# A change to a kernel

A Trainium2 kernel in Tile. Each change is traced through the code before it is run; then its result is given, and at the end why.

## The inputs

From the reference program:

~~~python
D_MODEL = 1024
BATCH = 1
SEQ = 2048
DEPTH = 1
D_MIX = 2 * D_MODEL
D_ATT = D_MIX // 2
D_MLSTM = D_MIX - D_ATT
ATT_HEADS = 8
ATT_HEAD_DIM = D_ATT // ATT_HEADS
DILATED_PATTERNS = ((128, 1), (512, 4), (2048, 16))
MLSTM_HEADS = 4
MLSTM_HEAD_DIM = D_MLSTM // MLSTM_HEADS
QKV_BLOCK = 4
CONV_WIDTH = 4
MLSTM_CHUNK = 64
NORM_EPS = 1e-6
D_IN = 4 * D_ATT + 3 * D_MLSTM
kernel_name = "hybrid_dilated_attn_mlstm_block"
_drawn_inputs = setup_inputs
def setup_inputs(seed: int = 0) -> dict:
    key = jax.random.key(seed)
    ks = jax.random.split(key, 14)
    f32 = jnp.float32
    nrm = lambda k, shape, scale: jax.random.normal(k, shape, f32) * scale
    nblk = D_MLSTM // QKV_BLOCK
    return {
        "x": nrm(ks[0], (BATCH, SEQ, D_MODEL), 1.0),
        "norm_g": 1.0 + nrm(ks[1], (DEPTH, D_MODEL), 0.02),
        "w_in": nrm(ks[2], (DEPTH, D_MODEL, D_IN), D_MODEL ** -0.5),
        "conv_w": nrm(ks[3], (DEPTH, CONV_WIDTH, D_MLSTM), CONV_WIDTH ** -0.5),
        "conv_b": nrm(ks[4], (DEPTH, D_MLSTM), 0.02),
        "w_qm": nrm(ks[5], (DEPTH, nblk, QKV_BLOCK, QKV_BLOCK), QKV_BLOCK ** -0.5),
        "w_km": nrm(ks[6], (DEPTH, nblk, QKV_BLOCK, QKV_BLOCK), QKV_BLOCK ** -0.5),
        "w_vm": nrm(ks[7], (DEPTH, nblk, QKV_BLOCK, QKV_BLOCK), QKV_BLOCK ** -0.5),
        "w_if": nrm(ks[8], (DEPTH, 3 * D_MLSTM, 2 * MLSTM_HEADS), (3 * D_MLSTM) ** -0.5),
        "b_i": nrm(ks[9], (DEPTH, MLSTM_HEADS), 0.1),
        "b_f": jnp.linspace(3.0, 6.0, MLSTM_HEADS, dtype=f32)[None] + nrm(ks[10], (DEPTH, MLSTM_HEADS), 0.1),
        "hn_g": 1.0 + nrm(ks[11], (DEPTH, D_MLSTM), 0.02),
        "w_out": nrm(ks[12], (DEPTH, D_MIX, D_MODEL), D_MIX ** -0.5),
        "final_g": 1.0 + nrm(ks[13], (D_MODEL,), 0.02),
    }
def setup_inputs(seed=0):
    import zlib
    import numpy as np
    out = dict(_drawn_inputs(seed))
    spreads = {}
    factors = {'norm_g': 2.957, 'conv_b': 4.993, 'b_i': 200.0, 'hn_g': 67.446, 'final_g': 20.414}
    for name, (base, spread) in spreads.items():
        noise = np.random.default_rng([zlib.crc32(name.encode()), seed]).standard_normal(out[name].shape)
        drawn = base * np.exp(spread * noise) if base else spread * noise
        out[name] = __import__('jax').numpy.asarray(drawn.astype(out[name].dtype))
    for name, factor in factors.items():
        out[name] = (out[name] * factor).astype(out[name].dtype)
    return out
~~~

## The kernel

This version passes the check below. Parts that the changes do not touch are left out, as marked.

~~~python
import math
from contextlib import ExitStack
import concourse.bass as bass
import concourse.tile as tile
from concourse import mybir
from concourse._compat import with_exitstack
F32 = mybir.dt.float32
F32R = mybir.dt.float32r
BF16 = mybir.dt.bfloat16
AF = mybir.ActivationFunctionType
ALU = mybir.AluOpType
PSUM = bass.MemoryType.PSUM
DRAM = bass.MemoryType.DRAM
T = 2048
D = 1024
KT = D // 128
AH = 8
MH = 4
NB = T // 128
EPS = 1e-6
BIG = 1e30
@with_exitstack
# ... lines 23 to 40 left out
):
    nc = tc.nc
    f = lambda ap: ap.bitcast(F32)
    const = ctx.enter_context(tc.tile_pool(name="const", bufs=1))
    dram = ctx.enter_context(tc.tile_pool(name="dram", bufs=1, space=DRAM))
    def dtile(name, shape):
        return dram.tile(shape, F32, name=name)
# ... lines 48 to 64 left out
    sc = const.tile([128, 160], F32, name="sc")
    nc.scalar.dma_start(sc, shape_c)
    ng = const.tile([128, KT], F32, name="ng")
# ... lines 68 to 70 left out
    def rsqrt(pool, v, n):
        y = pool.tile([128, n], F32, name=f"rs_y{n}", bufs=2)
        t = pool.tile([128, n], F32, name=f"rs_t{n}", bufs=2)
        yi = y.bitcast(mybir.dt.int32)
        nc.vector.tensor_scalar(yi, v.bitcast(mybir.dt.int32), 1, None, op0=ALU.logical_shift_right)
        nc.vector.tensor_scalar(yi, yi, -1.0, float(0x5F3759DF), op0=ALU.mult, op1=ALU.add)
        for c in (3.0, 12.0, 768.0):
# ... lines 78 to 85 left out
    def split(hi, lo, raw):
        nc.scalar.activation(hi, raw, AF.Copy)
        nc.vector.tensor_tensor(lo, raw, f(hi), ALU.subtract)
    hg = const.tile([128, KT], F32, name="hg")
    halo = const.tile([128, KT, 3], F32, name="halo")
    bif = const.tile([64, 2], F32, name="bif")
    gcol = const.tile([128, 3, 64], F32, name="gcol")
    decb = const.tile([128, 64], F32, name="decb")
    ph = ExitStack()
    wpool = ph.enter_context(tc.tile_pool(name="wpool", bufs=1))
    hx = ExitStack()
    hpool = hx.enter_context(tc.tile_pool(name="hpool", bufs=1))
    ps1 = hx.enter_context(tc.tile_pool(name="ps1", bufs=1, space=PSUM))
    px = ExitStack()
    xpool = px.enter_context(tc.tile_pool(name="xpool", bufs=1, side="right"))
    G = xpool.tile([128, KT, 128], F32, name="G")
    Wv = xpool.tile([128, KT, 128], F32, name="Wv")
    weff = xpool.tile([128, 2, KT, 32], F32, name="weff")
    cw = xpool.tile([128, KT, 4], F32, name="cw")
    cb = xpool.tile([128, KT], F32, name="cb")
    def scratch(tag, bufs=1):
        return xpool.tile([128, 512], F32, name=tag, bufs=bufs)
    def aux():
        return ps1.tile([128, 512], F32, name="aux")
    def htile(m, part, dtype=F32R):
        return hpool.tile([128, 4, 512], dtype, name=f"h{m}{part}")
    A_OPS = {2: ("21", 1, "22"), 4: ("22", 0, None), 1: ("11", 1, "22"), 3: ("11", 0, None),
             5: ("11", 1, "12"), 6: ("21", -1, "11"), 7: ("12", -1, "22")}
    B_OPS = {2: ("11", 0, None), 4: ("21", -1, "11"), 1: ("11", 1, "22"), 3: ("12", -1, "22"),
             5: ("22", 0, None), 6: ("11", 1, "12"), 7: ("21", 1, "22")}
    ORDER = (2, 4, 1, 3, 5, 6, 7)
    H = {}
    def build(hi, lo, s, a, sign, b, eng=nc.vector):
        if sign:
            eng.tensor_tensor(s, a, b, ALU.add if sign > 0 else ALU.subtract)
        else:
            s = a
        split(hi, lo, s)
    def norm_first():
# ... lines 125 to 127 left out
        def load_x(g):
            for i in range(4):
                if i % 2 == 0:
                    two = htile((3, 7)[g], "hl"[i // 2], F32).rearrange("p (b a) c -> p b (a c)", b=2)
                r0 = g * 512 + i * 128
                nc.sync.dma_start(two[:, i % 2], x[r0:r0 + 128, :])
                xt.append(two[:, i % 2])
        def squares(g):
            ss = xpool.tile([128, 4], F32, name=f"sx{g}")
            for i in range(4):
                jk = scratch("xc", 2).bitcast(BF16)
                nc.scalar.activation(jk, xt[4 * g + i], AF.Square, accum_out=ss[:, i:i + 1])
            return ss
        def inverse(ss):
            nc.vector.tensor_scalar(ss, ss, 1.0 / D, EPS, op0=ALU.mult, op1=ALU.add)
            return rsqrt(xpool, ss, 4)
        def scale(g, rs, n):
            for i in range(4):
                xs = xt[4 * g + i][:, n * 512:(n + 1) * 512]
                nc.vector.tensor_scalar(xs, xs, rs[:, i:i + 1], None, op0=ALU.mult)
        def flips(g, n):
            for k in range(4 * n, 4 * n + 4):
                ps = aux() if k % 2 else ps1.tile([128, 512], F32, name="gate")
                for i in range(4):
                    nc.tensor.transpose(ps[:, i * 128:(i + 1) * 128], xt[g * 4 + i][:, k * 128:(k + 1) * 128], ident)
                yield k % 4, ps, ng[:, k:k + 1]
        def flip_to(raw, g, n):
            for k, ps, gain in flips(g, n):
                nc.scalar.activation(raw[:, k], ps, AF.Copy, scale=gain)
        def combine(m, ks=range(4), eng=nc.gpsimd):
            a, sign, b = B_OPS[m]
            if m not in H:
                H[m] = (htile(m, "h"), htile(m, "l"))
            hi, lo = H[m]
            for k in ks:
                build(hi[:, k], lo[:, k], scratch("th", 2), hw[a][:, k], sign, hw[b][:, k] if b else None, eng)
# ... lines 164 to 186 left out
        hw["22"] = wpool.tile([128, 2, 1027], F32, name="o1", bufs=2).rearrange(
# ... lines 188 to 200 left out
    def norm_later():
        raw_tag = {"11": "vm", "21": "qm", "12": "y"}
        for b in range(4):
            raw = {}
            for g in range(2):
                r0 = 1024 + g * 512 + b * 128
                xh = [scratch("xc", 2) for _ in range(2)]
                ss = xpool.tile([128, 2], F32, name="ss2", bufs=2)
# ... lines 209 to 212 left out
                v1 = xpool.tile([128, 1], F32, name="ss1", bufs=2)
# ... lines 214 to 219 left out
                for i in range(2):
# ... lines 221 to 224 left out
                    raw[n] = ps1.tile([128, 512], F32, name="gate") if n == "22" else scratch(raw_tag[n])
# ... lines 226 to 239 left out
    def h_reload():
# ... lines 241 to 243 left out
        def load(n):
            if n < len(todo):
                m, k = todo[n]
                got[n] = scratch(tags[n % 5], 2 if n % 5 in (0, 3) else 1)
                nc.sync.dma_start(got[n], s_d[m - 1, k])
# ... lines 249 to 259 left out
    def prep_weights():
# ... lines 261 to 272 left out
        nc.vector.tensor_tensor(prod, a.rearrange("p (i g d) -> p i g d", g=8, d=4),
                                wm[:, 0:16, None, :].to_broadcast([128, 16, 8, 4]), ALU.mult)
        nc.vector.tensor_reduce(dots.rearrange("p i e g -> p (i e) g"), prod, axis=mybir.AxisListType.X, op=ALU.add)
        nc.vector.tensor_tensor(both, dots[:, 0], dots[:, 1], ALU.add)
        nc.vector.tensor_scalar(weff[:, 0, :, 0:8], both, 0.5, None, op0=ALU.mult)
        nc.vector.tensor_tensor(prod[:, 0:8], b[:, 0:256].rearrange("p (e g d) -> p e g d", g=8, d=4),
                                wm[:, 16:24, None, :].to_broadcast([128, 8, 8, 4]), ALU.mult)
        nc.vector.tensor_reduce(weff[:, 1, :, 0:8], prod[:, 0:8], axis=mybir.AxisListType.X, op=ALU.add)
        prod = y[:, 256:384].rearrange("p (e c d) -> p e c d", c=4, d=4)
        nc.vector.tensor_tensor(prod, b[:, 256:384].rearrange("p (e c d) -> p e c d", c=4, d=4),
                                wm[:, 0:8, None, :].to_broadcast([128, 8, 4, 4]), ALU.mult)
        nc.vector.tensor_reduce(g4, prod, axis=mybir.AxisListType.X, op=ALU.add)
        nc.vector.tensor_scalar(g4, g4, 1.0 / 64.0, None, op0=ALU.mult)
        nc.vector.tensor_tensor(G.rearrange("p e (n c) -> p e n c", c=4), g4[:, :, None, :].to_broadcast([128, KT, 32, 4]), bk, ALU.mult)
# ... lines 287 to 291 left out
    QUAD = {"q": 0, "k": 2, "v": 4, "z": 6, "x": 8, "o": 10, "m": 12}
    Wraw = {}
    Wop = {}
    O = {}
    def load_raw(st, blocks=("21", "22", "11", "12")):
        hf, kind, j = st
        for n in blocks:
            t = wpool.tile([128, 4, 256], F32, name=f"w{n}")
            nc.sync.dma_start(t, w_in[QUAD[kind] + j, int(n[1]) - 1, int(n[0]) - 1].rearrange("p (k c) -> p k c", k=4))
            Wraw[n] = t
    def w_build(m):
        a, sign, b = A_OPS[m]
        hi = wpool.tile([128, 4, 256], F32R, name="whi", bufs=3)
        lo = wpool.tile([128, 4, 256], F32R, name="wlo", bufs=3)
        s = wpool.tile([128, 4, 256], F32, name="ws") if sign else None
        build(hi, lo, s, Wraw[a], sign, Wraw[b] if b else None)
        return hi, lo
    PS = {}
    def mm(out, lhsT, rhs, start, stop):
        nc.tensor.matmul(out, lhsT, rhs, start=start, stop=stop, skip_group_check=True)
    def product(st, m):
        kind = st[1]
        if m in (2, 1, 3, 5):
            PS[m] = ps1.tile([128, 2, 512], F32, name="pb", bufs=2)
        elif m == 4:
            PS[m] = ps1.tile([128, 2, 512], F32, name="pa")
# ... lines 318 to 339 left out
    def new_out(st, c):
        hf, kind, j = st
        o = wpool.tile([128, 2, 1027], F32, name=f"o{c}", bufs=1 + c)
        O[st, c] = o
        if kind == "x":
            for i in range(2):
                if hf == 0:
                    nc.vector.memset(o[:, i, 0:3], 0.0)
                else:
                    nc.vector.tensor_copy(o[:, i, 0:3], halo[:, 4 * j + 2 * c + i, :])
    def view(st, c, g):
        o = O[st, c]
        if st[1] in "vo":
            return o.rearrange("p a b -> p (a b)")[:, g * 1024:(g + 1) * 1024].rearrange("p (a b) -> p a b", a=2)
        if st[1] == "k":
            return o[:, :, 3:].rearrange("p a (r q) -> p a r q", r=4)[:, :, :, g * 128:(g + 1) * 128]
        return o[:, :, 3 + g * 512:3 + (g + 1) * 512]
    def evac(st, m):
        def order(ps):
            return ps.rearrange("p a (j r) -> p a r j", r=4) if st[1] == "k" else ps
        def cp(dst, ps):
            nc.scalar.activation(dst, order(ps), AF.Copy)
        def tt(dst, ps, sign, src, op=ALU.add):
            ps = order(ps)
            if sign < 0:
                nc.vector.tensor_tensor(dst, src, ps, ALU.subtract)
            else:
                nc.vector.tensor_tensor(dst, ps, src, op)
# ... lines 368 to 384 left out
    def residues(t):
        return t.rearrange("p (r q) -> p r q", r=4)
    def chunks(t, e, c, n):
        return t[c:c + n, e // 4, :, e % 4 * 128:e % 4 * 128 + 128].rearrange("c p t -> p c t")
    def silu2(dst, th, src):
        nc.scalar.activation(th, src, AF.Tanh, scale=0.5)
        nc.vector.scalar_tensor_tensor(dst, th, 1.0, src, op0=ALU.add, op1=ALU.mult)
    def post(st, c):
# ... lines 393 to 426 left out
        else:
            if hf == 0:
                nc.vector.tensor_copy(halo[:, e0:e0 + 2, :], o[:, :, 1024:1027])
            for i in range(2):
# ... lines 431 to 466 left out
                if first:
                    PS["g"] = ps1.tile([128, 512], F32, name="gate")
# ... lines 469 to 550 left out
    def q_load(d, g):
        nc.sync.dma_start(f(qt)[:, g], q_d[d["h"]][:, g * 512:(g + 1) * 512])
    def k_load(pool, h):
        d = {"h": h, "k": pool.tile([128, T], F32R, name="k"), "bl": pool.tile([128, 1024], F32, name="bl")}
        bl = d["bl"]
        nc.sync.dma_start(f(d["k"]), k_d[h])
        nc.sync.dma_start(bl[:, 256:768], alibi_c[h][:, 256:768])
        nc.sync.dma_start(bl[:, 768:1024], alibi_c[h][:, 0:256])
        nc.gpsimd.tensor_copy(bl[:, 0:256].rearrange("p (b r j) -> p b r j", b=2, r=4),
                              bl[:, 768:1024].rearrange("p (b j r) -> p b r j", b=2, r=4))
        return d
    def qk_split(d, g):
        qr = d["qr", g] = by_r[-1]
        c = -1.0 / math.sqrt(128.0)
        hi, lo = qhi[:, g % 2], qt[:, g]
        nc.scalar.activation(hi, f(lo), AF.Copy, scale=c)
        nc.vector.scalar_tensor_tensor(lo, f(lo), c, f(hi), op0=ALU.mult, op1=ALU.subtract)
        for i, t in enumerate((hi, lo)):
            nc.gpsimd.tensor_copy(residues(qr[:, i, g % 2]), t.rearrange("p (j r) -> p r j", r=4))
        hi, lo = (residues(d[n])[:, :, g * 128:(g + 1) * 128] for n in ("kh", "k"))
        nc.scalar.activation(hi, f(lo), AF.Copy)
        nc.vector.tensor_tensor(lo, f(lo), f(hi), ALU.subtract)
# ... lines 573 to 578 left out
    def build_to(n):
        while built[0] < min(n, len(stream)):
            st, m = stream[built[0]]
            Wop[st, m] = w_build(m)
            built[0] += 1
            if m == 7 and built[0] > 7 or built[0] == 7:
                if built[0] < len(stream):
                    load_raw(stream[built[0]][0])
    def run_post(n):
        while n and todo:
            try:
                next(todo[0])
                n -= 1
            except StopIteration:
                todo.pop(0)
    KO = ()
    def keep_order(start, engines):
        last = {}
        for ins in nc.cur_bb.bb.instructions[start:]:
            if ins.engine in engines:
                if ins.engine in last:
                    tc.add_manual_dep(ins, last[ins.engine].name, mybir.DependencyInfo(
                        mybir.DependencyClass.NoSync, mybir.DependencyReason.DATA), reason="issue order")
                last[ins.engine] = ins
    nf = norm_first()
    begin = len(nc.cur_bb.bb.instructions)
    reload = h_reload()
    for i, (st, m) in enumerate(stream):
# ... lines 607 to 610 left out
        build_to(i + 3 if i > 3 else 0)
        if i == 7 * len(kinds) - 7:
            next(reload)
        for _ in product(st, m):
            run_post(1 if i > 10 else 0)
        evac(st, m)
        if i == 3:
            keep_order(begin, KO)
        if st == steps[len(kinds) - 1]:
            next(reload)
        if i % 7 == 6:
# ... lines 622 to 624 left out
        if st == steps[-2] and m == ORDER[0]:
# ... lines 626 to 628 left out
            pre = prex.enter_context(tc.tile_pool(name="pre", bufs=1, side="right"))
            qt = pre.tile([128, 4, 512], F32R, name="q")
            qhi = pre.tile([128, 2, 512], F32R, name="qh")
# ... lines 632 to 636 left out
    pm = px.enter_context(tc.tile_pool(name="pm", bufs=2, space=PSUM))
    pq = px.enter_context(tc.tile_pool(name="pq", bufs=2, space=PSUM))
    pt = px.enter_context(tc.tile_pool(name="pt", bufs=2, space=PSUM))
    pu = px.enter_context(tc.tile_pool(name="pu", bufs=2, space=PSUM))
    def head_tiles(at, d):
# ... lines 642 to 644 left out
        for n, shape, bufs in (("vn", [128, 16, 128], 2), ("vc", [128, 16, 128], 2), ("zs", [128, T], 1)):
            d[n] = at.tile(shape, F32, name=n, bufs=bufs)
# ... lines 647 to 654 left out
        d["st"] = at.tile([128, 64], F32, name="st", bufs=2)
        d["oL"] = at.tile([128, T], F32, name="oL", bufs=2)
        d["oR"] = at.tile([128, T], F32, name="oR", bufs=2)
        return d
    def qk(at, d, u):
        R, b = u
        g, r = b // 4, b % 4
        kh, kl, bl, st = d["kh"], d["k"], d["bl"], d["st"]
        ps = pq.tile([128, 512], F32, name="pq")
# ... lines 664 to 673 left out
        def keys(t):
            k = ks(t)
            if n == 128:
                k = k[:, None] if R else k
                k = k.to_broadcast([k.shape[0], 2, *k.shape[2:]])
            return k
        qhr, qlr = (d["qr", g][:, i, g % 2] for i in range(2))
        qh, ql = (t[:, r * 128:(r + 1) * 128] for t in ((qhr, qlr) if R else (qhi[:, g % 2], qt[:, g])))
# ... lines 682 to 685 left out
        s = at.tile([128, 512], F32, name="s", bufs=3)
# ... lines 687 to 691 left out
    def flip(at, d, u, s, n):
        R, b = u
        pp = pt.tile([128, 512], F32, name="pt")
        for i in range(n // 128):
            nc.tensor.transpose(pp[:, i * 128:(i + 1) * 128], s[:, i * 128:(i + 1) * 128], ident)
        p = at.tile([128, 512], F32, name="p", bufs=3)
        if R and n < 384:
            nc.vector.tensor_copy(p[:, :n], pp[:, :n])
        else:
            nc.scalar.activation(p[:, :n], pp[:, :n], AF.Copy)
        return p
    def pv(d, u, p, n):
        R, b = u
        i = b % 4
        if i == 0:
            d["op", R] = pm.tile([128, 512], F32, name="pm")
# ... lines 708 to 719 left out
    def head_stats(at, d):
        h = d["h"]
        ps = pt.tile([128, 512], F32, name="pt")
        nc.tensor.transpose(ps[:64, :128], d["st"], ident)
        sr = at.tile([128, 512], F32, name="s", bufs=3)[:64, :128]
# ... lines 725 to 728 left out
        sL = at.tile([64, 2, 32], F32, name="sL")
        sR = at.tile([64, 2, 32], F32, name="sR")
# ... lines 731 to 736 left out
        w = at.tile([64, 2, 32], F32, name="w")
        m = at.tile([64, 32], F32, name="m")
# ... lines 739 to 748 left out
        wp = at.tile([64, 2, 2, 32], F32R, name="wp")
# ... lines 750 to 753 left out
        wr = d["wr"] = at.tile([8, 1024], F32R, name="wr", bufs=1)
        nc.sync.dma_start(f(wr), wm_d[h].rearrange("a q (b t) -> (a q b) t", b=2))
    def spread(d, n, q):
        pw = pt.tile([128, 512], F32, name="pt")
        nc.tensor.matmul(pw, sel[:, 2 * q + n // 2], d["wr"][:, n % 2 * 512:n % 2 * 512 + 512], start=True, stop=True)
        return residues(pw)
    def head_merge(at, d):
        h = d["h"]
        oL, oR, zs = d["oL"], d["oR"], d["zs"]
# ... lines 763 to 779 left out
    def attention(at):
# ... lines 781 to 786 left out
        D_ = {}
        S_ = {}
        P_ = {}
        for i in range(len(units) + 3):
            if i < len(units):
                h, u = units[i]
                if i == 0:
                    by_r.append(at.tile([128, 2, 2, 512], F32R, name="oL", bufs=2))
                    kh = at.tile([128, T], F32R, name="oR", bufs=2)
# ... lines 796 to 798 left out
                S_[i] = qk(at, D_[h], u)
            if 0 <= i - 2 < len(units):
                h, u = units[i - 2]
                s, n = S_[i - 2]
# ... lines 803 to 806 left out
            if i < len(units):
# ... lines 808 to 815 left out
                if R and b == 11 and h + 1 < AH:
                    head_tiles(at, D_[h + 1])
                    D_[h + 1]["kh"] = (at, ax[0])[h % 2].tile([128, T], F32R, name="kh")
# ... lines 819 to 842 left out
    def mlstm(mp):
        C = mp.tile([128, KT, 257], F32, name="C")
        V = [mp.tile([128, 2, 257], F32, name=f"v{n}") for n in range(2)]
        for v in V:
            nc.gpsimd.memset(v[:, :, 256:257], 1.0)
        L = {}
        SM = {}
        HM = {}
        def load(c, p):
            cs = slice(c * 128, (c + 1) * 128)
            nb = mp.tile([128, 2, 2, 128], F32, name="nb", bufs=2)
# ... lines 854 to 856 left out
            q = mp.tile([128, 4, 128], F32, name="q", bufs=2)
            nc.sync.dma_start(q.rearrange("p e t -> p (e t)"), qm_d[c, p])
            xc = mp.tile([128, 4, 128], F32, name="xc", bufs=2)
# ... lines 860 to 862 left out
            ot = mp.tile([128, 512], F32, name="ot", bufs=2)
            nc.sync.dma_start(ot, o_d[cs, p * 512:(p + 1) * 512])
            L[c, p] = [v, q, xc, nb, ot]
        def prepare(c, p):
            q, nb = L[c, p][1], L[c, p][3]
            E = mp.tile([128, 2, 128], F32, name="E", bufs=2)
            nc.gpsimd.affine_select(E, nb[:, :, 0, :], pattern=[[0, 2], [1, 128]], compare_op=ALU.is_ge,
                                    fill=-BIG, base=0, channel_multiplier=-1)
            qs = mp.tile([128, 4, 128], F32, name="qs", bufs=2)
            if c:
                nc.gpsimd.tensor_tensor(qs.rearrange("p (i e) t -> p i e t", e=2), q.rearrange("p (i e) t -> p i e t", e=2),
                                        nb[:, :, 1, None, :].to_broadcast([128, 2, 2, 128]), ALU.mult)
            L[c, p] += [E, qs]
        def unit(c, p, nxt):
# ... lines 877 to 882 left out
            ps = pt.tile([128, 512], F32, name="pt").rearrange("p (i t) -> p i t", i=4)
# ... lines 884 to 890 left out
            if c < NB - 1:
                ps = pt.tile([128, 512], F32, name="pt").rearrange("p (i t) -> p i t", i=4)
                for i in range(4):
                    nc.tensor.transpose(ps[:, i, :], xc[:, i, :], ident)
                kw = mp.tile([128, 4, 128], F32, name="kw")
# ... lines 896 to 900 left out
            hm = mp.tile([128, 2, 256], F32, name="hm", bufs=4)
            HM[c, p] = hm
            for i in range(2):
                j = (2 * p + i) * 16 + c
                u = pu.tile([128, 512], F32, name="pu")
# ... lines 906 to 915 left out
            for i in range(2):
                j = (2 * p + i) * 16 + c
                for e in range(2):
                    if c < NB - 1:
                        u = pu.tile([128, 512], F32, name="pu")
# ... lines 921 to 929 left out
        def norm(c):
# ... lines 931 to 933 left out
            for p in range(2):
                z = mp.tile([128, 4, 128], F32, name="z", bufs=2)
# ... lines 936 to 940 left out
            for h in range(MH):
                jk = mp.tile([128, 256], BF16, name="jkm", bufs=2)
# ... lines 943 to 947 left out
            nc.vector.tensor_scalar(sm[:, 3, :], sm[:, 3, :], EPS, None, op0=ALU.add)
            rs = rsqrt(mp, sm[:, 3, :], 4)
            nc.vector.tensor_tensor(sm[:, 3, :], rs, sm[:, 1, :], ALU.mult)
            yield
            for h in range(MH):
                hm = hms[h // 2][:, h % 2]
                nc.vector.tensor_scalar(hm, hm, sm[:, 0, h:h + 1], sm[:, 3, h:h + 1], op0=ALU.add, op1=ALU.mult)
            yield
            for p in range(2):
                ps = pt.tile([128, 512], F32, name="pt").rearrange("p (i t) -> p i t", i=4)
                for i in range(4):
                    nc.tensor.transpose(ps[:, i, :], hms[p][:, i // 2, (i % 2) * 128:(i % 2 + 1) * 128], ident)
                nc.vector.tensor_tensor(zs[p], zs[p], ps, ALU.mult)
                yield
                yield
                nc.sync.dma_start(mls_d[c, p], zs[p].rearrange("p e t -> p (e t)"))
        load(0, 0)
        prepare(0, 0)
        tail = None
        for c in range(NB):
            SM[c] = mp.tile([128, 4, MH], F32, name="sm", bufs=2)
            for p in range(2):
                nxt = (c, 1) if p == 0 else (c + 1, 0)
                for n, _ in enumerate(unit(c, p, nxt if nxt[0] < NB else None)):
                    yield
                    if tail and n % 2:
                        if next(tail, "end") == "end":
                            tail = None
                        else:
                            yield
            for _ in tail or ():
                yield
            tail = norm(c)
        for _ in tail:
            yield
    def raw_tile():
        raws[0] += 1
        if raws[1] and raws[0] % 3 == 0:
            return pre.tile([128, 512], F32, name="qh")
        return woB.tile([128, 512], F32, name="wor", bufs=2)
    def att_tiles(b, i):
        if i == 0:
            pool, tag = ((pre, "q"), (ax[0], "qr"), (at, "kh"), (at, "k"))[mixes[0] % 4]
            mixes[0] += 1
            MIX[b] = pool.tile([128, 2, 2, 4, 128], F32R, name=tag)
        t = MIX[b]
        raw = raw_tile().rearrange("p (e t) -> p e t", e=4)
        nc.sync.dma_start(raw, att_d[4 * i:4 * i + 4, :, b * 128:(b + 1) * 128].rearrange("e p t -> p e t"))
        split(t[:, i, 0], t[:, i, 1], raw)
    def load_wo(e):
        pool, tag, bufs = ((at, "vn", 2), (at, "vc", 2), (ax[0], "kh", 1), (pre, "k", 1),
                           (at, "oL", 2), (at, "oR", 2), (at, "vn", 2), (at, "vc", 2))[e]
        t = pool.tile([128, 2, D], F32R, name=tag, bufs=bufs)
        for n in range(2):
            c = slice(n * 512, (n + 1) * 512)
            raw = raw_tile()
            nc.sync.dma_start(raw, w_out[e * 128:(e + 1) * 128, c])
            split(t[:, 0, c], t[:, 1, c], raw)
            yield
        wo[e] = t
    def early():
        raw = {}
        W = {}
        M = {}
        def w_get(n, e):
            raw["w", n, e] = woB.tile([128, 512], F32, name="wor", bufs=2)
            nc.sync.dma_start(raw["w", n, e], w_out[(KT + e) * 128:(KT + e + 1) * 128, n * 512:(n + 1) * 512])
        def w_split(n, e):
            t = W[n, e] = woB.tile([128, 2, 512], F32R, name=f"we{e}")
            split(t[:, 0], t[:, 1], raw.pop(("w", n, e)))
        def m_get(n, b, i):
            raw["m", n, b, i] = woB.tile([128, 512], F32, name="wor", bufs=2)
            nc.sync.dma_start(raw["m", n, b, i], mls_d[b, i])
        def m_split(n, b, i):
            t = M[n, b, i] = woB.tile([128, 2, 4, 128], F32R, name="me", bufs=3)
            split(t[:, 0], t[:, 1], raw.pop(("m", n, b, i)).rearrange("p (e t) -> p e t", e=4))
        def x_get(n, b):
            raw["x", n, b] = woB.tile([128, 512], F32, name="xe", bufs=2)
            nc.sync.dma_start(raw["x", n, b], x[b * 128:(b + 1) * 128, n * 512:(n + 1) * 512])
        seq = [(n, b) for n in range(2) for b in range(NB)]
        late = None
        w_get(0, 0)
        m_get(0, 0, 0)
        w_split(0, 0)
        m_split(0, 0, 0)
        yield 0
        for e in range(1, 8):
            w_get(0, e)
            if e == 4:
                m_get(0, 0, 1)
                w_split(0, e)
                m_split(0, 0, 1)
            else:
                w_split(0, e)
            if e % 2:
                yield 0
        for s, (n, b) in enumerate(seq):
            nxt = seq[s + 1] if s + 1 < len(seq) else None
            swap = nxt and nxt[0] != n
            x_get(n, b)
            acc = pu.tile([128, 512], F32, name="pu")
            for e in range(8):
                i, j = e // 4, e % 4
                w, m = W[n, e], M[n, b, i]
                nc.tensor.matmul(acc, m[:, 0, j], w[:, 0], start=e == 0, stop=False)
                nc.tensor.matmul(acc, m[:, 1, j], w[:, 0], start=False, stop=False)
                nc.tensor.matmul(acc, m[:, 0, j], w[:, 1], start=False, stop=e == 7)
                yield 1
                if e == 0 and late:
                    nc.sync.dma_start(y_d[late[1] * 128:(late[1] + 1) * 128, late[0] * 512:(late[0] + 1) * 512], late[2])
                    late = None
                if swap:
                    if e in (1, 2):
                        w_get(1, e - 1)
                    if e >= 5:
                        w_split(1, e - 5)
                        w_get(1, e - 3)
                elif nxt:
                    if e in (0, 3):
                        m_get(*nxt, e // 3)
                    if e == 4:
                        m_split(*nxt, 0)
            xr = raw.pop(("x", n, b))
            nc.vector.tensor_tensor(xr, xr, acc, ALU.add)
            late = (n, b, xr)
            if swap:
                for e in range(3, 8):
                    w_split(1, e)
                    if e < 6:
                        w_get(1, e + 2)
                    elif e < 8:
                        m_get(*nxt, e - 6)
                    yield 0
                m_split(*nxt, 0)
                m_split(*nxt, 1)
                yield 0
            elif nxt:
                m_split(*nxt, 1)
        nc.sync.dma_start(y_d[late[1] * 128:(late[1] + 1) * 128, late[0] * 512:(late[0] + 1) * 512], late[2])
    def out_acc():
        pool, tag = ((pq, "pq"), (pm, "pm"), (pu, "pu"), (pt, "pt"))[accs[0] // 2 % 4]
        accs[0] += 1
        return pool.tile([128, 512], F32, name=tag)
    def out_mm(pss, b, e, ns=(0, 1)):
        m = MIX[b]
        i, j = e // 4, e % 4
        for n in ns:
            cols = slice(n * 512, (n + 1) * 512)
            nc.tensor.matmul(pss[n], m[:, i, 0, j], wo[e][:, 0, cols], start=e == 0, stop=False)
            nc.tensor.matmul(pss[n], m[:, i, 1, j], wo[e][:, 0, cols], start=False, stop=False)
            nc.tensor.matmul(pss[n], m[:, i, 0, j], wo[e][:, 1, cols], start=False, stop=e == KT - 1)
    def out_fin(pss, b):
        xr = at.tile([128, 2, D], F32, name="zs")[:, 0] if b % 2 == 0 else at.tile([128, D], F32, name="wr")
        nc.sync.dma_start(xr, y_d[b * 128:(b + 1) * 128, :])
        s2 = at.tile([128, 2], F32, name="s2", bufs=2)
        for n in range(2):
            cols = slice(n * 512, (n + 1) * 512)
            nc.vector.tensor_tensor(xr[:, cols], xr[:, cols], pss[n], ALU.add)
            jk = at.tile([128, 512], F32, name="s", bufs=3)
            nc.scalar.activation(jk, xr[:, cols], AF.Square, accum_out=s2[:, n:n + 1])
        out_norm(xr, s2, b)
    def out_norm(xr, s2, b, scaled=None):
        ss = at.tile([128, 1], F32, name="ss", bufs=2)
        nc.vector.tensor_tensor(ss, s2[:, 0:1], s2[:, 1:2], ALU.add)
        nc.vector.tensor_scalar(ss, ss, 1.0 / D, EPS, op0=ALU.mult, op1=ALU.add)
        rs = rsqrt(at, ss, 1)
        for n in range(2):
            cols = slice(n * 512, (n + 1) * 512)
            if n == scaled:
                nc.scalar.activation(xr[:, cols], xr[:, cols], AF.Copy, scale=rs)
            else:
                nc.vector.scalar_tensor_tensor(xr[:, cols], xr[:, cols], rs, fg[n], op0=ALU.mult, op1=ALU.mult)
            nc.sync.dma_start(out[b * 128:(b + 1) * 128, cols], xr[:, cols])
    def out_last(pss, b):
        xr = at.tile([128, 2, D], F32, name="zs")[:, 0] if b % 2 == 0 else at.tile([128, D], F32, name="wr")
        nc.sync.dma_start(xr, y_d[b * 128:(b + 1) * 128, :])
        s2 = at.tile([128, 2], F32, name="s2", bufs=2)
        for n in range(2):
            cols = slice(n * 512, (n + 1) * 512)
            for e in range(KT):
                out_mm(pss, b, e, (n,))
            nc.vector.tensor_tensor(xr[:, cols], xr[:, cols], pss[n], ALU.add)
            jk = at.tile([128, 512], F32, name="s", bufs=3)
            nc.scalar.activation(jk, xr[:, cols], AF.Square, accum_out=s2[:, n:n + 1])
            if n == 0:
                nc.vector.tensor_tensor(xr[:, cols], xr[:, cols], fg[0], ALU.mult)
        out_norm(xr, s2, b, 0)
    MIX = {}
    wo = {}
    mixes = [0]
    accs = [0]
    raws = [0, False]
    acc = {}
    total, done, start, end, lag = 16 * 25, 0, 18, 180, 3
    at = prex.enter_context(tc.tile_pool(name="at", bufs=1, side="right"))
    ax = []
    by_r = []
    sel = at.tile([8, 4, 128], F32R, name="sel")
    nc.vector.tensor_tensor(sel, ident[:8, 0:4, None].to_broadcast([8, 4, 128]),
                            ident[:8, 4:8, None].to_broadcast([8, 4, 128]), ALU.add)
    work = attention(at)
    for i in range(start):
        next(work)
        run_post(1)
    run_post(1000)
    ph.close()
    ax.append(ctx.enter_context(tc.tile_pool(name="ax", bufs=1)))
    by_r.append(ax[0].tile([128, 2, 2, 512], F32R, name="qr"))
    with tc.tile_pool(name="mp", bufs=1) as mp:
        side = mlstm(mp)
        for i in range(start, end):
            next(work)
            while done < total * (i + 1 - start) // (end - start) and next(side, "end") != "end":
                done += 1
        for _ in side:
            pass
        for i in range(lag):
            next(work)
    woB = ctx.enter_context(tc.tile_pool(name="woB", bufs=1))
    extra = early()
    loads = [g for e in range(4) for g in (load_wo(e),)]
    owed = 0.0
    i = end + lag
    for _ in work:
        owed += 2.6 if i < 259 else 2.0
        while owed >= 1.0:
            owed -= 1.0
            if next(extra, 1) == 0:
                owed = 0.0
        if i >= 230 and loads and next(loads[0], "end") == "end":
            loads.pop(0)
        i += 1
    loads += [load_wo(e) for e in range(4, 8)]
    raws[1] = True
    fg = [pool.tile([128, 512], F32, name="bl") for pool in (pre, at)]
    for n in range(2):
        nc.sync.dma_start(fg[n], final_g[:, n * 512:(n + 1) * 512].to_broadcast([128, 512]))
    for _ in extra:
        if loads and next(loads[0], "end") == "end":
            loads.pop(0)
    for g in loads:
        for _ in g:
            pass
    for b in range(4):
        att_tiles(b, 0)
        acc[b] = [out_acc() for _ in range(2)]
        for e in range(4):
            out_mm(acc[b], b, e)
    for b in range(NB):
        if b >= 4:
            att_tiles(b, 0)
            acc[b] = [out_acc() for _ in range(2)]
        att_tiles(b, 1)
        if b == NB - 1:
            out_last(acc[b], b)
            break
        for e in range(4 if b < 4 else 0, KT):
            out_mm(acc[b], b, e)
        out_fin(acc[b], b)
    prex.close()
    px.close()
def _shape_constants():
    import numpy as np
    sc = np.zeros((128, 160), np.float32)
    sc[:, :128] = np.eye(128)
    sc[:, 128:] = np.arange(128)[:, None] // 4 == np.arange(32)[None]
    q = np.arange(128)[:, None]
    dist_l = 128 + q - np.arange(256)[None]
    ok_l = (dist_l >= 0) & (dist_l <= 128)
    col = np.arange(512)[None]
    dist_r = 512 * (3 - col // 128) + 4 * (q - col % 128)
    mult = ((dist_r <= 512).astype(np.int64) + ((q - col) % 4 == 0)) * (dist_r >= 0)
    al = np.zeros((AH, 128, 768), np.float32)
    for h in range(AH):
        slope = 2.0 ** (-8.0 * (h + 1) / AH)
        al[h, :, :256] = np.where(ok_l, slope * dist_l, BIG)
        al[h, :, 256:] = np.where(mult > 0, slope * dist_r - np.log(np.maximum(mult, 1)), BIG)
    return sc, al
def kernel(**inputs):
    import numpy as np
    import concourse.bacc as _bacc
    from concourse.bass_utils import run_bass_kernel_spmd as _run
    a = {k: np.asarray(v) for k, v in inputs.items()}
    c = np.ascontiguousarray
    w = a["w_in"][0].reshape(2, 4, 128, 14, 2, 256).transpose(3, 0, 4, 2, 1, 5)
    wm = np.stack([a[n][0].reshape(KT, 128, 4) for n in ("w_qm", "w_km", "w_vm")])
    wif = a["w_if"][0].reshape(3, KT, 32, 4, 8)
    sc, al = _shape_constants()
    arrays = {
        "x": c(a["x"][0]),
        "norm_g": c(a["norm_g"][0].reshape(KT, 128).T),
        "w_in": c(w.reshape(14, 2, 2, 128, D)),
        "conv_w": c(a["conv_w"][0].reshape(4, KT, 128).transpose(2, 1, 0)),
        "conv_b": c(a["conv_b"][0].reshape(KT, 128).T),
        "w_m": c(wm.transpose(2, 0, 1, 3).reshape(128, 96)),
        "w_km_r": c(np.repeat(a["w_km"][0].reshape(KT, 32, 16), 4, axis=1).transpose(1, 0, 2).reshape(128, 128)),
        "w_if_r": c(np.repeat(wif, 4, axis=2).transpose(2, 0, 1, 4, 3).reshape(128, 768)),
        "b_if": c(np.stack([np.repeat(a["b_i"][0], NB), np.repeat(a["b_f"][0], NB)], axis=1)),
        "hn_g": c(a["hn_g"][0].reshape(KT, 128).T),
        "w_out": c(a["w_out"][0]),
        "final_g": c(a["final_g"][None]),
        "shape_c": sc,
        "alibi_c": al,
    }
    nc = _bacc.Bacc("TRN2", target_bir_lowering=False, num_devices=1)
    args = [nc.dram_tensor(f"in_{n}", v.shape, mybir.dt.from_np(v.dtype), kind="ExternalInput").ap()
            for n, v in arrays.items()]
    args.append(nc.dram_tensor("out_0", (T, D), F32, kind="ExternalOutput").ap())
    with tile.TileContext(nc) as tc:
        kernel_body(tc, *args)
    r = _run(nc, [{f"in_{n}": v for n, v in arrays.items()}], core_ids=[0])
    return r.results[0]["out_0"].reshape(1, T, D)
~~~

## The check

Each version is built for the chip and then run in the instruction-level simulator with its race detector on. The run must end, and the outputs must be finite and agree with the reference within bounds. A version can fail by a data race, a semaphore race, a deadlock, NaN or inf, wrong values, a read of memory that it has not written, or a refusal by the build. The simulator fills memory that was never written with NaN and refuses most reads of bytes that still belong to an earlier tile. Tile gives a tile its slot at its first write; tiles of one tag take their slots in the order in which the code first writes them, while other ready work may be reordered; a deadlock over slots is found when the kernel is built.

## Change 1, to the kernel above

~~~diff
--- before.py
+++ after.py
@@ -1145,6 +1145,7 @@
     sel = at.tile([8, 4, 128], F32R, name="sel")
     nc.vector.tensor_tensor(sel, ident[:8, 0:4, None].to_broadcast([8, 4, 128]),
                             ident[:8, 4:8, None].to_broadcast([8, 4, 128]), ALU.add)
+    begin2 = len(nc.cur_bb.bb.instructions)
     work = attention(at)
     for i in range(start):
         next(work)
@@ -1204,6 +1205,7 @@
         for e in range(4 if b < 4 else 0, KT):
             out_mm(acc[b], b, e)
         out_fin(acc[b], b)
+    keep_order(begin2, (mybir.EngineType.PE, mybir.EngineType.DVE, mybir.EngineType.Activation))
     prex.close()
     px.close()
 def _shape_constants():
~~~

### Trace

1. Hunks.
 - Hunk 1: `begin2 = len(nc.cur_bb.bb.instructions)` is taken after the `sel` add and before `work = attention(at)`. It touches no buffer.
 - Hunk 2: `keep_order(begin2, (PE, DVE, Activation))` runs after the last output block and before `prex.close()`. No tile, bank, tag, shape or index changes. Only NoSync edges are added, over everything from attention to the end.

2. What do the edges do? `last[ins.engine] = ins` runs after `tc.add_manual_dep(ins, last[ins.engine].name, ...)`, so each PE, DVE or ACT instruction gets an edge to the one written before it. The edge points from later to earlier. The only earlier call passes `KO`, which is `()`, so until now nothing was pinned. SP and GpSimd stay free. The three engines must now issue exactly in code order.

3. Can an order equal to code order be unsatisfiable? Plain data edges always point backwards in code, so they close no cycle. Slot waits can point forward: the first write of a new tile waits for every accessor of the old tile, and one such accessor may be written later in the code. The question is whether some tag has more live tiles than `bufs` in code order, with the releasing reader written after the new tile's own reader on a pinned engine.

4. Tag "wor", pool `woB`, `bufs=2`. It is used by `w_get` and `m_get` in `early()`, and by `raw_tile()` in `load_wo` and `att_tiles`. Alone, `early()` keeps at most two raws outstanding: in the prologue `w_get(0, 0)`, `m_get(0, 0, 0)`, then both splits; with `e == 4`, `w_get`, `m_get`, then both splits. That closes within two slots.

5. Interleaving. The loop takes `next(extra, 1)` while `owed >= 1.0`, then for `i >= 230` one `next(loads[0])`. It starts at i = 183. The five prologue `yield 0` each clear `owed`, so they use i = 183 to 187. From i = 188 the count of `yield 1` after k = i-187 trips is floor(2.6k), eight per s.
 - i=230: k=43, 111 yields, s=13, e=6. Only one m raw is outstanding. load_wo(0) takes its n=0 raw as the second slot.
 - i=231: 114 yields, s=14, e=1. One is outstanding; n=1 fits.
 - i=232: 117 yields, s=14, e=4. Two are outstanding, but this `next` ends load_wo(0) without a raw.
 - i=233: 119 yields, s=14, e=6. One is outstanding; load_wo(1) n=0 fits.
 - i=234: 122 yields, s=15, e=1. None is outstanding; n=1 fits.
 - i=235: 124 yields, e=3. `w_get(1, 0)` and `w_get(1, 1)` are outstanding; load_wo(1) ends without a raw.
 - i=236: 127 yields, s=15, e=6.

6. State at i=236. s=15 is (0, 15) and the next entry is (1, 0), so `swap` is true. After the e=5 yield the code ran `w_split(1, e - 5)` = w_split(1,0), then `w_get(1, e - 3)` = w_get(1,2). Both slots hold w(1,1) and w(1,2), unread in code order. `load_wo(2)` now runs `raw = raw_tile()`; `raws[1]` is still False, so it is a third "wor". Its DMA must wait for w(1,1) to be released.

7. Who releases w(1,1)? `split(t[:, 0], t[:, 1], raw.pop(("w", n, e)))` in w_split(1,1), reached only after the e=6 yield resumes, at i=237. It is one ACT copy and one DVE subtract. Before it in code stands `split(t[:, 0, c], t[:, 1, c], raw)` of load_wo(2), again ACT then DVE.
 - Unpinned: the w_split(1,1) copy is ready and may go ahead, so the slot frees.
 - Pinned: w_split(1,1) ACT waits for load_wo(2) ACT by the chain; that waits for its DMA; the DMA waits for the release; the release waits for w_split(1,1). The cycle is closed, whatever SP does.

8. Does the count rest on hidden lines? The body of `attention` is partly left out, but the arithmetic needs only one `next(work)` per i and at least 237 trips. `range(len(units) + 3)` and the constant 259 fit 256 units. Rounding of `owed` could move a yield by one at most. At the e=5 yield, w(1,0) and w(1,1) would be outstanding, and the same cycle forms with w_split(1,0).

9. A second place: in `for _ in extra`, loads step after every yield. At the e=4 yield both `m_get(*nxt, 0)` and `m_get(*nxt, 1)` are outstanding, and a load raw there can meet the same cycle with m_split. Two raws in three still go to "wor".

10. Races and values: the edges only restrict order, so every data edge and datum stays as before. No space or operand rule is touched.

11. Weighing. The slot cycle on "wor" at i=236 is independent of schedule, because the chain forces it. Tile looks for slots while the kernel is built, so the forecast is a deadlock found at build, ahead of any simulation. The remaining doubt is the builder's treatment of NoSync edges as hard ordering.

Verdict before the run: it deadlocks (chance of passing: 5 in 100).

### Result

The version deadlocked.

~~~text
DeadlockException: Deadlock detected!
Tile qh_18704 (needed by I-18705, InstDMACopy from kernel.py::1004) is waiting for a slot of tag 'qh' (without tag= or offset=, a tile's tag is its name) of pool 'pre' (bufs=1); all of that tag's slots are held by qh_9184.
Tile bl_18697 (needed by I-18699, InstDMACopy from kernel.py::1185) is waiting for a slot of tag 'bl' (without tag= or offset=, a tile's tag is its name) of pool 'at' (bufs=1); all of that tag's slots are held by bl_16306.
Tile zs_16984 (needed by I-16993, InstDMACopy from kernel.py::654) is waiting for a slot of tag 'zs' (without tag= or offset=, a tile's tag is its name) of pool 'at' (bufs=1); all of that tag's slots are held by zs_15994.
Tile xe_17957 (needed by I-17958, InstDMACopy from kernel.py::1026) is waiting for a slot of tag 'xe' (without tag= or offset=, a tile's tag is its name) of pool 'woB' (bufs=2); all of that tag's slots are held by xe_17607, xe_17860.
Tile wor_17676 (needed by I-17677, InstDMACopy from kernel.py::1004) is waiting for a slot of tag 'wor' (without tag= or offset=, a tile's tag is its name) of pool 'woB' (bufs=2); all of that tag's slots are held by wor_17641, wor_17670.
If the tiles on a line above must be live at the same time, raise bufs= for their tag or give some of them another tag.
  line 1258, in kernel: with tile.TileContext(nc) as tc:
~~~

## Trying a fix

Steps 6 and 7 found this fault: `wor_17641` and `wor_17670` are w(1,1) and w(1,2), `wor_17676` is the raw of load_wo(2), filled by I-17677. Step 9 names its second place. `load_wo` must wait while `early()` holds two raws; that keeps every edge and adds no space.

~~~diff
--- before.py
+++ after.py
@@ -1000,4 +1000,6 @@
         t = pool.tile([128, 2, D], F32R, name=tag, bufs=bufs)
         for n in range(2):
+            while sum(key[0] != "x" for key in raw_open) > 1:
+                yield
             c = slice(n * 512, (n + 1) * 512)
             raw = raw_tile()
@@ -1007,5 +1009,5 @@
         wo[e] = t
     def early():
-        raw = {}
+        raw = raw_open
         W = {}
         M = {}
@@ -1138,4 +1140,5 @@
     accs = [0]
     raws = [0, False]
+    raw_open = {}
     acc = {}
     total, done, start, end, lag = 16 * 25, 0, 18, 180, 3
~~~

The shared dictionary lists the "w" and "m" raws that await their split. `load_wo` now opens a "wor" tile only beside at most one of them and splits it in the same step, so code order needs two slots at both places. `early()` empties the dictionary, so the last drain ends. Space is unchanged, and delayed loads fall where attention has released more. The risk is another slot cycle behind this one, in the tail or at a left-out line; the printed tail tags count out. Chance of passing: 84 in 100.

The patched version passed the check.

The run confirms that the guard removes the slot deadlock with all three engines still pinned to the end; the patched version was not run on a chip. It cures the fault at both places and takes back no edge. It gives up some early `load_wo` steps, written later now, and would also hold back raws in "qh" that need no wait. No run tested step 9's place alone. That no further slot cycle hid behind the first was counted from printed tags, with parts of `attention` left out, and the pass bears it out.

## Why change 1 failed

The rule that decides the case is that Tile, when all slots of a tag are held, refuses a new tile a slot until every accessor of an earlier tile of the tag is done, and a pinned engine reaches its own accessors of that tile only after all that is written before them on that engine. With two slots, a third raw whose split is written before the splits of both held raws can therefore never be filled. Before the change, no `keep_order` edge reached these splits, so the split of an older raw could pass the split of the new one on ACT and DVE.

On a chip. The build stops while the instructions are being ordered, so no program exists and nothing reaches a chip.

The trace in hindsight. The forecast of a deadlock at build was right. Steps 5 to 7 decided it, and they hold: the recount gives floor(2.6 × 49) = 127 yields at i = 236, hence s = 15, e = 6, with two raws held and a third requested. Step 8 inferred 256 units from the constant 259, with `attention` partly left out; the message agrees with the place reached. Step 9's second place was counted only as possible; the patched version guards it, and no run tried it alone. The result settles step 11's doubt: the builder treats these NoSync edges as hard ordering.

To carry over. When a change pins the engines that read staging tiles to code order, count the unread tiles of each shared tag at every point where interleaved generators request one more. If the count exceeds `bufs` and the releasing reader is written after the new tile's own reader on a pinned engine, the slots deadlock.
